# A change to a kernel

A Trainium2 kernel in raw Bass. Each change is traced through the code before it is run; then its result is given, and at the end why.

## The inputs

From the reference program:

~~~python
D_MODEL = 1024
BATCH = 1
SEQ = 512
DEPTH = 1
HEAD_DIM = 64
GROUP_WIDTH = D_MODEL // 4
MIX_WIDTH = 4 * GROUP_WIDTH
N_GROUP_HEADS = GROUP_WIDTH // HEAD_DIM
SHORT_CONV_K = 3
DSWA_CONFIGS = ((128, 1), (512, 4), (2048, 16))
POOL_WINDOWS = (2, 4, 8, 16)
POOL_GROUP = GROUP_WIDTH // len(POOL_WINDOWS)
ROPE_THETA = 500000.0
ROPE_DIM = HEAD_DIM // 4
Q_BLOCK = 128
MEM_LEN = 256
XA_HEADS = 4
XA_HEAD_DIM = D_MODEL // XA_HEADS
D_FF = ((8 * D_MODEL // 3 + 127) // 128) * 128
FFN_CONV_K = 3
RMS_EPS = 1e-6
NEG_INF = -1e30
FORGET_BIAS_INIT = 3.0
N_IN = 3 * GROUP_WIDTH + 3 * GROUP_WIDTH + 3 * GROUP_WIDTH + N_GROUP_HEADS + GROUP_WIDTH
N_MIXERS = 2
N_HYENA_LAYERS = (DEPTH + N_MIXERS - 1) // N_MIXERS
N_NA_LAYERS = DEPTH // N_MIXERS
GRID_W = 64
HY_SHORT_CONV = 3
HY_EMB_DIM = 33
HY_N_BANDS = (HY_EMB_DIM - 1) // 2
HY_FILTER_WIDTH = 64
HY_FAST_DECAY_PCT = 0.3
HY_SLOW_DECAY_PCT = 1.5
HY_DECAY_TARGET = 1e-2
NA_HEADS = 16
NA_KH = 8
NA_KW = 16
def setup_inputs(seed=0):
    out = dict(first_inputs(seed))
    for name, value in second_inputs(seed + 1).items():
        if name != "x":
            out[name + "_2"] = value
    return out
def setup_inputs(seed=0):
    import zlib
    import numpy as np
    out = dict(_drawn_inputs(seed))
    spreads = {}
    factors = {'b_forget': 64.0,
     'pool_scale': 5.553,
     'g_xa': 8.0,
     'g_mem': 8.0,
     'g_ffn': 3.406,
     'norm_mix_2': 3.19,
     'norm_ffn_2': 13.656,
     'norm_final_2': 23.158,
     'hy_b_in_2': 3.112,
     'hy_conv_b_2': 3.36,
     'hy_f_b1_2': 8.0,
     'hy_f_b2_2': 8.0,
     'hy_f_b3_2': 8.0,
     'hy_f_freq_2': 8.0,
     'hy_b_out_2': 27.577}
    for name, (base, spread) in spreads.items():
        noise = np.random.default_rng([zlib.crc32(name.encode()), seed]).standard_normal(out[name].shape)
        drawn = base * np.exp(spread * noise) if base else spread * noise
        out[name] = __import__('jax').numpy.asarray(drawn.astype(out[name].dtype))
    for name, factor in factors.items():
        out[name] = (out[name] * factor).astype(out[name].dtype)
    return out
~~~

## The kernel

This version passes the check below. Parts that the changes do not touch are left out, as marked.

~~~python
from contextlib import ExitStack
import concourse.bass as bass
import numpy as np
from concourse import mybir
F32 = mybir.dt.float32
F32R = mybir.dt.float32r
I32 = mybir.dt.int32
ACT = mybir.ActivationFunctionType
ALU = mybir.AluOpType
AX = mybir.AxisListType
P = 128
D = 1024
T = 512
M = 256
KT = D // P
NT = T // P
HD = 64
FF = 2816
FT = FF // P
FFN_GROUPS = (8, 8, 6)
# ... lines 21 to 28 left out
PI_IN = 3.1415925
HALF_PI = float(np.float32(np.pi / 2))
# ... lines 31 to 37 stand in the diff
n_pairs = 0
for name, pairs in SECTIONS:
    FIRST[name] = n_pairs
    n_pairs += pairs
PAIRS = n_pairs
VEC = {}
# ... lines 44 to 48 left out
    VEC[name] = n_cols
    n_cols += cols
VECS = n_cols
MLP_JOB = (2, 8, 12)
def program(nc, a):
    with ExitStack() as ctx:
        base = 16512
        def at(name, shape, dt, offset):
            return nc.alloc_sbuf_tensor_at(name, shape, dt, offset=base + offset)
        def sem(name):
            return ctx.enter_context(nc.semaphore(name))
        KB = 1024
        h = at("h", [P, KT, T], F32, 0)
        op_hi = [at("opA_hi", [P, KT, T], F32R, 16 * KB), at("opB_hi", [P, KT, T], F32R, 48 * KB)]
        op_lo = [at("opA_lo", [P, KT, T], F32R, 32 * KB), at("opB_lo", [P, KT, T], F32R, 64 * KB)]
# ... lines 64 to 67 left out
        vecs = at("vecs", [P, VECS], F32, o); o += 4 * ((VECS + 7) // 8 * 8)
        ident = at("ident", [P, P], F32, o); o += 512
        ones = at("ones", [P, P], F32, o); o += 512
        rstd = at("rstd", [P, T], F32, o); o += 2048
# ... lines 72 to 83 left out
        filter_norm = at("filter_norm", [P, 8], F32, o); o += 32
        gvec_first = at("gvec_first", [P, KT], F32, o); o += 32
        c1 = (o + 31) // 32 * 32
# ... lines 87 to 123 left out
        bias = at("bias", [P, T], F32, c2 + 8 * KB)
# ... lines 125 to 128 left out
        z_pad = at("z_pad", [P, 2, 2, 520], F32, c1)
        conv = at("conv", [P, 2, 2, T], F32, c1 + 9 * KB)
        s_feat = at("s_feat", [P, KT, T], F32, c1 + 18 * KB)
# ... lines 132 to 137 stand in the diff
        g_dram = nc.dram_tensor("g_dram", [2, 4, P, 2 * T], F32, kind="Internal").ap()
        x_in = [sem(f"x_in{i}") for i in range(4)]
        raw_in = [sem("raw_in0"), sem("raw_in1")]
        vecs_in, small_in, mem_in = sem("vecs_in"), sem("small_in"), sem("mem_in")
        tri_in, pool_in, late_in, mask_in, x_again = (sem(n) for n in (
            "tri_in", "pool_in", "late_in", "mask_in", "x_again"))
        g_out = [sem("g_out0"), sem("g_out1")]
        g_back = [sem("g_back0"), sem("g_back1")]
        hi_ready, lo_ready = sem("hi_ready"), sem("lo_ready")
        chunk_done, bank_read = sem("chunk_done"), sem("bank_read")
        made_ones = sem("made_ones")
        next_hi, next_lo, squared, summed = sem("next_hi"), sem("next_lo"), sem("squared"), sem("summed")
        norm_sum, norm_mean, norm_root, norm_rstd = sem("norm_sum"), sem("norm_mean"), sem("norm_root"), sem("norm_rstd")
# ... lines 151 to 161 left out
        bcast_done, bcast_read = sem("bcast_done"), sem("bcast_read")
        vt_done, vt_read = sem("vt_done"), sem("vt_read")
        gen_done, gen_exp, gen_taps, gen_abs, gen_fold, gen_hi, gen_lo = (sem(n) for n in (
            "gen_done", "gen_exp", "gen_taps", "gen_abs", "gen_fold", "gen_hi", "gen_lo"))
        decay_abs, fnorm_done, fnorm_read, g_staged = (sem(n) for n in ("decay_abs", "fnorm_done", "fnorm_read", "g_staged"))
        tapped, conved, gated, act_prod, act_hi, act_lo = (sem(n) for n in (
            "tapped", "conved", "gated", "act_prod", "act_hi", "act_lo"))
        hz_bias, hz_tap, hz_done = sem("hz_bias"), sem("hz_tap"), sem("hz_done")
        st_done, st_hi, st_lo = sem("st_done"), sem("st_hi"), sem("st_lo")
# ... lines 171 to 181 stand in the diff
            start, tiles = (SCORE_AT[u % 4], u % 4 + 1) if u < 32 else (M * (u % 4), M // P)
            return scores[:, start:start + tiles * P]
        class Steps:
            def __init__(self, eng, counter):
                self.eng, self.counter, self.n, self.origin = eng, counter, 0, None
            def link(self, ins):
                ins.then_inc(self.counter, 1)
                self.n += 1
                self.eng.wait_ge(self.counter, self.n if self.origin is None else self.origin + self.n)
            def start(self, i, per):
                self.origin, self.per, self.before = i * per, per, self.n
            def end(self, count):
                assert self.n - self.before == self.per, (self.n - self.before, self.per)
                self.origin, self.n = None, self.before + count * self.per
# ... lines 196 to 207 left out
        def _(pool):
# ... lines 209 to 250 left out
            pool.wait_ge(gen_exp, 16)
            pool.wait_ge(gen_done, 8)
# ... lines 253 to 258 stand in the diff
            def load_spectrum(n):
                pool.dma_start(g_spec[:, n % 2].rearrange("p a t -> p (a t)"), g_dram[n // 4, n % 4]).then_inc(g_back[n % 2], 16)
            load_spectrum(0)
            load_spectrum(1)
            for n in range(8):
                t = spec[:, n % 2]
                pool.wait_ge(spec_mul, n + 1)
# ... lines 266 to 270 left out
        def _(act):
            A = nc.scalar
            def split_hi(m, p, first=False):
                act.wait_ge(raw_in[p], 16 * m + 16)
                if not first:
                    act.wait_ge(chunk_done, 4 * m + (2 * p - 2))
                A.copy(w_hi[:, p, :], raw[:, p, :]).then_inc(hi_ready, 1)
            def split_after(g):
                if g + 2 < PAIRS:
                    split_hi((g + 2) // 2, g % 2)
# ... lines 281 to 396 left out
                if u == 15:
                    exp_unit(16)
# ... lines 399 to 404 stand in the diff
                        if gname:
                            if tile is None:
                                hi = op_hi[dst][:, bass.ds(d + j, 1), :].rearrange("p a t -> p (a t)")
                                g = (gvec_first[:, bass.ds(d + j, 1)] if gname == "gvec_first" else
                                     vecs[:, bass.ds(d + (VEC[gname] + j), 1)])
                            else:
                                hi = op_hi[dst][:, tile, :]
                                g = vec(gname, tile)
                            A.activation(hi, h[:, bass.ds(d + j, 1), :].rearrange("p a t -> p (a t)"), ACT.Copy,
                                         scale=g).then_inc(next_hi, 1)
                        A.activation(sq[:, j, :], h[:, bass.ds(d + j, 1), :].rearrange("p a t -> p (a t)"),
                                     ACT.Square).then_inc(squared, 1)
                        if gname == "gvec_first":
                            A.activation(sq_next[:, j, :], h[:, bass.ds(d + j, 1), :].rearrange("p a t -> p (a t)"), ACT.Square,
                                         scale=vecs[:, bass.ds(d + (VEC["g_final"] + j), 1)]).then_inc(squared_next, 1)
# ... lines 420 to 432 stand in the diff
                act.wait_ge(masked, 32 + u + 1)
                A.activation(unit_scores(32 + u), ps[:, 4 + u % 2, 0:M], ACT.Exp, scale=-1.0,
                             bias=low[:, u:u + 1], accum_out=total[:, u:u + 1]).then_inc(exped, 1)
# ... lines 436 to 452 left out
            def ffn_up(section, count, base_tiles, gated_only):
                with act.Fori(0, count // 2) as i:
                    for p in range(2):
                        m = FIRST[section] // 2 + i
# ... lines 457 to 475 stand in the diff
                    for p in range(2):
                        split_hi(FIRST[section] // 2 + i + 1, p)
            for g in range(3):
                ffn_up(f"up1_{g}", FFN_GROUPS[g], 8 * g, 0)
                if g < 2:
                    ffn_down(f"down1_{g}")
# ... lines 482 to 529 stand in the diff
                if g < 2:
                    ffn_down(f"down2_{g}")
# ... lines 532 to 538 left out
        def _(dve):
            V = nc.vector
            S = Steps(dve, vstep)
            def split_lo(m, p):
                dve.wait_ge(hi_ready, 2 * m + (p + 1))
                V.tensor_tensor(w_lo[:, p, :], raw[:, p, :], w_hi[:, p, :].bitcast(F32), ALU.subtract).then_inc(lo_ready, 1)
            def split_after(g):
                if g + 2 < PAIRS:
                    split_lo((g + 2) // 2, g % 2)
            def product(c):
                dve.wait_ge(chunk_done, c + 1)
# ... lines 550 to 564 left out
            def lo_part(out, src, hi):
                return V.tensor_tensor(out, src, hi.bitcast(F32), ALU.subtract)
# ... lines 567 to 829 left out
            def tail(first, gname, dst, isq, iop, bias_name=None, unroll=False):
                S.link(V.memset(acc[:], 0.0))
                if gname == "gvec_first":
                    S.link(V.memset(acc_next[:], 0.0))
                def one(m, p, d, n):
# ... lines 835 to 847 stand in the diff
                            dve.wait_ge(next_hi, n + (8 * iop + j + 1))
                            V.scalar_tensor_tensor(op_lo[dst][:, bass.ds(d + j, 1), :].rearrange("p a t -> p (a t)"), hd, g,
                                                   op_hi[dst][:, bass.ds(d + j, 1), :].rearrange("p a t -> p (a t)").bitcast(F32),
                                                   ALU.mult, ALU.subtract).then_inc(next_lo, 1)
                        dve.wait_ge(squared, n + (8 * isq + j + 1))
                        V.tensor_tensor(acc[:], acc[:], sq[:, j, :], ALU.add).then_inc(summed, 1)
                        dve.wait_ge(summed, n + (8 * isq + j + 1))
                        if gname == "gvec_first":
                            dve.wait_ge(squared_next, n + (j + 1))
                            V.tensor_tensor(acc_next[:], acc_next[:], sq_next[:, j, :], ALU.add).then_inc(summed_next, 1)
                            dve.wait_ge(summed_next, n + (j + 1))
# ... lines 859 to 871 stand in the diff
            dve.wait_ge(x_again, 16)
            tail("w_out", "g_xa", 0, 1, 1)
# ... lines 874 to 900 left out
            S.link(V.tensor_tensor(gvec_first[:], vec("g_final", 0, 8), vec("norm_mix_2", 0, 8), ALU.mult))
# ... lines 902 to 929 left out
            def down(section):
# ... lines 931 to 938 left out
                dve.wait_ge(bank_read, 2 * FIRST[section] + 8)
# ... lines 940 to 945 left out
            dve.wait_ge(norm_sum, 4)
# ... lines 947 to 955 stand in the diff
            dve.wait_ge(norm_rstd, 6)
            V.memset(z_pad[:, :, :, 0:1], 0.0)
            S.link(V.memset(z_pad[:, :, :, 1 + T:2 + T], 0.0))
            hy_pairs = FIRST["hy_in"]
            def hy_conv(i, p, finish):
                m = hy_pairs // 2 + i
                for j in range(2):
                    product(4 * m + (2 * p + j))
                    V.tensor_tensor(z_pad[:, p, j, 1:1 + T], ps[:, 2 * p + j, :], rstd[:], ALU.mult).then_inc(bank_read, 1)
                split_lo(m + 1, p)
                for j in range(2):
                    f = 4 * i + (2 * p + j)
                    dve.wait_ge(hz_tap, f + 1)
                    S.link(V.scalar_tensor_tensor(conv[:, p, j, :], z_pad[:, p, j, 0:T],
                                                  vecs[:, bass.ds(f + VEC["hy_conv"], 1)], conv[:, p, j, :], ALU.mult, ALU.add))
                    finish(j, V.scalar_tensor_tensor, z_pad[:, p, j, 2:2 + T], vecs[:, bass.ds(f + (VEC["hy_conv"] + 48), 1)],
                           conv[:, p, j, :])
            with dve.Fori(0, 4) as i:
                S.start(i, 8)
                for p in range(2):
                    def into_s(j, stt, z, w, c):
                        S.link(stt(c, z, w, c, ALU.mult, ALU.add))
                        if j == 1:
                            V.tensor_tensor(s_feat[:, bass.ds(2 * i + p, 1), :].rearrange("p a t -> p (a t)"), conv[:, p, 0, :],
# ... lines 980 to 1051 stand in the diff
                    for p in range(2):
                        m = FIRST[section] // 2 + i
                        n = 2 * i + (base_tiles + p)
                        for j in range(2):
                            product(4 * m + (2 * p + j))
                            V.tensor_tensor(z_pad[:, p, j, 0:T], ps[:, 2 * p + j, :], rstd[:], ALU.mult).then_inc(bank_read, 1)
                        split_lo(m + 1, p)
                        dve.wait_ge(bank_read, 4 * m + (2 * p + 2))
# ... lines 1060 to 1067 stand in the diff
                    down(f"down2_{g}")
            tail("down2_2", None, None, 5, None, unroll=True)
# ... lines 1070 to 1074 left out
        def _(pe):
            W = nc.tensor
            def weight(part, p, j, k):
                return part[:, p, j * CHUNK + k * P:j * CHUNK + (k + 1) * P]
            def passes(out, w, x, start, stop):
                W.matmul(out, w[0], x[0], start=start, stop=False)
                W.matmul(out, w[0], x[1], start=False, stop=False)
                return W.matmul(out, w[1], x[0], start=False, stop=stop)
            def pair_ready(g):
                pe.wait_ge(lo_ready, g + 1)
            def chunk(p, j, x, out, ks=range(KT), n_k=KT, operand=None, count=0):
                for k in ks:
                    if operand is not None:
                        pe.wait_ge(operand, count + k + 1)
# ... lines 1089 to 1108 stand in the diff
                            chunk_norms(c)
                for c in range(wide, 4):
                    p, j = c // 2, c % 2
                    if j == 0:
                        pe.wait_ge(lo_ready, 2 * m + p + 1)
# ... lines 1114 to 1120 stand in the diff
                        for j in range(2):
                            pe.wait_ge(bank_read, 4 * m + (2 * p + j - 3))
                            chunk(p, j, x, ps[:, 2 * p + j, :], range(n_k), n_k).then_inc(chunk_done, 1)
            X = [(op_hi[0], op_lo[0]), (op_hi[1], op_lo[1])]
            def norm_matmul(isq, bank=7):
                pe.wait_ge(summed, 8 * isq + 8)
                W.matmul(ps[:, bank, :], ones[:], acc[:], start=True, stop=True).then_inc(norm_sum, 1)
# ... lines 1128 to 1252 left out
            def keys_broadcast(s):
                pe.wait_ge(gen_taps, s)
# ... lines 1255 to 1273 stand in the diff
            pe.wait_ge(misc_read, 21)
            qk_unit(0)
            qk_unit(1)
            pe.wait_ge(mem_lo, KT)
            for u, (s, i) in enumerate(UNITS):
# ... lines 1279 to 1321 left out
                if i == 3 and n == 3:
# ... lines 1323 to 1325 left out
                        pe.wait_ge(vt_read, 4)
                    for t in range(4):
# ... lines 1328 to 1334 stand in the diff
            pe.wait_ge(pv_lo, 4)
            pe.wait_ge(bank_read, 2 * FIRST["w_out"])
# ... lines 1337 to 1386 left out
                    x_pv(u - 2)
            pe.wait_ge(pv_lo, 20)
# ... lines 1389 to 1409 stand in the diff
                        pair_ready(g)
                    pe.wait_ge(y_lo, 8 * half + 2 * q + 2)
                    for f in range(2):
# ... lines 1413 to 1425 stand in the diff
    pos = np.arange(T)
    n_fft = 2 * T
# ... lines 1428 to 1470 left out
def chunk_of(w, tile, n_k=KT):
# ... lines 1472 to 1474 left out
def kernel(**inputs):
# ... lines 1476 to 1478 left out
    const = constants()
# ... lines 1480 to 1487 stand in the diff
        for j in range(4):
            chunks.append(np.concatenate([const[part][j * P:(j + 1) * P] for part in ("inv_re", "inv_im")], axis=1))
# ... lines 1490 to 1500 left out
    def ffn(left, right, down):
        for g in range(3):
# ... lines 1503 to 1505 left out
            take(down[8 * g * P:(8 * g + FFN_GROUPS[g]) * P], range(8), FFN_GROUPS[g])
# ... lines 1507 to 1515 stand in the diff
    hy_cols = lambda x: by_tile(x)[:, hy_order]
    cols = {name: by_tile(v[name][0]) for name in ("g_mix", "g_xa", "g_mem", "g_ffn", "norm_mix_2", "norm_ffn_2", "pool_scale")}
    cols["g_final"] = by_tile(v["g_final"])
# ... lines 1519 to 1524 left out
    cols["hy_skip"] = by_tile(v["hy_skip_2"][0])
    cols["hy_b_out"] = by_tile(v["hy_b_out_2"][0])
# ... lines 1527 to 1529 left out
    vecs = np.concatenate([cols[name] for name in VEC], axis=1)
    pool_w = np.zeros((P, 2, P), np.float32)
    for i in range(4):
        at = 64 * (i % 2)
# ... lines 1534 to 1556 left out
~~~

## The check

Each version is built for the chip and then run in the instruction-level simulator with its race detector on. The run must end, and the outputs must be finite and agree with the reference within bounds. A version can fail by a data race, a semaphore race, a deadlock, NaN or inf, wrong values, a read of memory that it has not written, or a refusal by the build. The simulator fills memory that was never written with NaN and refuses most reads of bytes that still belong to an earlier tile.

## Change 1, to the kernel above

~~~diff
--- before.py
+++ after.py
@@ -31,7 +31,8 @@
 SECTIONS = [("w_in", 10), ("k_mem", 4), ("dft_g0", 2), ("v_mem", 4), ("dft_g1", 2), ("w_out", 4), ("xq", 4), ("xo", 4)]
 for g in range(3):
     SECTIONS += [(f"up1_{g}", FFN_GROUPS[g]), (f"down1_{g}", 4)]
-SECTIONS += [("hy_in", 12), ("dft_s0", 2), ("idft_0", 2), ("dft_s1", 2), ("idft_1", 2), ("hy_out", 4)]
+SECTIONS += [("hy_in", 12), ("dft_s0", 2), ("dft_s1a", 1), ("idft_0", 2), ("dft_s1b", 1), ("idft_1", 2),
+             ("hy_out", 4)]
 for g in range(3):
     SECTIONS += [(f"up2_{g}", FFN_GROUPS[g]), (f"down2_{g}", 4)]
 FIRST = {}
@@ -132,6 +133,7 @@
         x0_feat = at("x0_feat", [P, KT, T], F32, c1 + 34 * KB)
         g_spec = at("g_spec", [P, 2, 2, T], F32, c1 + 9 * KB)
         spec = at("spec", [P, 2, 4, T], F32, c1 + 50 * KB)
+        hy_tmp = at("hy_tmp", [P, 2, 2, T], F32, c1)
         sq_next = at("sq_next", [P, 2, T], F32, c1 + 18 * KB)
         acc_next = at("acc_next", [P, T], F32, c1 + 22 * KB)
         ps = ctx.enter_context(nc.psum_tensor("ps", [P, 8, T], F32))
@@ -171,11 +173,13 @@
         spec_mul, spec_sum, y_hi, y_lo = sem("spec_mul"), sem("spec_sum"), sem("y_hi"), sem("y_lo")
         squared_next, summed_next, gen_acc, acc_zero = sem("squared_next"), sem("summed_next"), sem("gen_acc"), sem("acc_zero")
         skip_s, hy_val, u_hi, u_lo = sem("skip_s"), sem("hy_val"), sem("u_hi"), sem("u_lo")
+        first_rstd, h2_scaled = sem("first_rstd"), sem("h2_scaled")
         h2_made, out_made, stored = sem("h2_made"), sem("out_made"), sem("stored")
         zeroed = sem("zeroed")
         block = ctx.enter_context(nc.Block())
         def vec(name, i=0, n=1):
             return vecs[:, VEC[name] + i:VEC[name] + i + n]
+        S_CHUNK = [2 * FIRST["dft_s0"] + j for j in range(4)] + [2 * FIRST[name] + j for name in ("dft_s1a", "dft_s1b") for j in range(2)]
         UNITS = [(s, i) for s in range(8) for i in range(NT)]
         SCORE_AT = [0, P, 3 * P, 6 * P]
         def unit_scores(u):
@@ -253,6 +257,13 @@
             pool.wait_ge(bcast_done, 4)
             pool.wait_ge(vt_done, 4)
             pool.dma_start(h[:], a["x_t"]).then_inc(x_again, 16)
+            pool.wait_ge(first_rstd, 1)
+            for k in range(KT):
+                nc.gpsimd.tensor_tensor(h[:, k, :], h[:, k, :], acc_next[:], ALU.mult).then_inc(h2_scaled, 1)
+            pool.wait_ge(h2_scaled, KT)
+            for k in range(KT):
+                nc.gpsimd.tensor_tensor(h[:, k, :], h[:, k, :], vec("g_final", k).to_broadcast([P, T]), ALU.mult
+                                        ).then_inc(h2_made, 1)
             for p in range(2):
                 pool.wait_ge(g_out[p], 64)
             pool.wait_ge(hz_done, 16)
@@ -399,6 +410,8 @@
             def tail(first, gname, dst, isq, iop, unroll=False):
                 def two(m, p, d, n):
                     for j in range(2):
+                        if j == 1 and p == 0 and not (unroll and 2 * m + 2 >= PAIRS):
+                            split_hi(m + 1, p)
                         act.wait_ge(bank_read, 4 * m + (2 * p + j + 1))
                         act.wait_ge(summed, n + (j - 1 + 8 * isq))
                         tile = d + j if isinstance(d, int) else None
@@ -420,13 +433,15 @@
                 if unroll:
                     for q in range(4):
                         two((FIRST[first] + q) // 2, q % 2, 2 * q, 2 * q)
-                        split_after(FIRST[first] + q)
+                        if q % 2:
+                            split_after(FIRST[first] + q)
                 else:
                     with act.Fori(0, 2) as i:
                         for p in range(2):
                             m = FIRST[first] // 2 + i
                             two(m, p, 4 * i + 2 * p, 4 * i + 2 * p)
-                            split_hi(m + 1, p)
+                            if p:
+                                split_hi(m + 1, p)
             tail("w_out", "g_xa", 0, 1, 1)
             root(2)
             def exp_x(u):
@@ -457,19 +472,20 @@
                         n = 2 * i + (base_tiles + p)
                         if not gated_only:
                             for j in range(2):
+                                if j == 1:
+                                    split_hi(m + 1, p)
                                 act.wait_ge(bank_read, 4 * m + (2 * p + j + 1))
                                 A.activation(conv[:, p, j, :], z_pad[:, p, j, 2:2 + T], ACT.Copy,
                                              scale=vecs[:, bass.ds(2 * i + (VEC["ffconv"] + 2 * 2 * FT + j * FT + base_tiles + p), 1)]
                                              ).then_inc(tapped, 1)
-                            split_hi(m + 1, p)
                             act.wait_ge(conved, n + 1)
                             A.activation(conv[:, p, 1, :], conv[:, p, 1, :], ACT.Silu).then_inc(gated, 1)
                         else:
-                            act.wait_ge(bank_read, 4 * m + (2 * p + 2))
+                            act.wait_ge(bank_read, 4 * m + (2 * p + 1))
                             A.activation(conv[:, p, 0, :], z_pad[:, p, 0, 0:T], ACT.Silu).then_inc(gated, 1)
                             split_hi(m + 1, p)
                         act.wait_ge(act_prod, n + (FT * gated_only + 1))
-                        A.copy(op_hi[1 - gated_only][:, bass.ds(2 * i + p, 1), :].rearrange("p a t -> p (a t)"),
+                        A.copy(op_hi[1][:, bass.ds(2 * i + p, 1), :].rearrange("p a t -> p (a t)"),
                                conv[:, p, 0, :] if not gated_only else conv[:, p, 1, :]).then_inc(act_hi, 1)
             def ffn_down(section):
                 with act.Fori(0, 2) as i:
@@ -482,48 +498,65 @@
             tail("down1_2", "gvec_first", 0, 3, 3, unroll=False)
             root(4)
             root(5)
-            with act.Fori(0, 6) as i:
+            def hy_taps(i, p):
+                m = FIRST["hy_in"] // 2 + i
+                for j in range(2):
+                    if j == 1:
+                        split_hi(m + 1, p)
+                    f = 4 * i + (2 * p + j)
+                    act.wait_ge(bank_read, 4 * m + (2 * p + j + 1))
+                    A.activation(z_pad[:, p, j, 1:1 + T], z_pad[:, p, j, 1:1 + T], ACT.Identity,
+                                 bias=vecs[:, bass.ds(f + VEC["hy_b_in"], 1)]).then_inc(hz_bias, 1)
+                    act.wait_ge(hz_bias, f + 1)
+                    A.activation(conv[:, p, j, :], z_pad[:, p, j, 1:1 + T], ACT.Identity,
+                                 scale=vecs[:, bass.ds(f + (VEC["hy_conv"] + 24), 1)],
+                                 bias=vecs[:, bass.ds(f + VEC["hy_conv_b"], 1)]).then_inc(hz_tap, 1)
+            with act.Fori(0, 4) as i:
                 for p in range(2):
-                    m = FIRST["hy_in"] // 2 + i
-                    for j in range(2):
-                        f = 4 * i + (2 * p + j)
-                        act.wait_ge(bank_read, 4 * m + (2 * p + j + 1))
-                        A.activation(z_pad[:, p, j, 1:1 + T], z_pad[:, p, j, 1:1 + T], ACT.Identity,
-                                     bias=vecs[:, bass.ds(f + VEC["hy_b_in"], 1)]).then_inc(hz_bias, 1)
-                        act.wait_ge(hz_bias, f + 1)
-                        A.activation(conv[:, p, j, :], z_pad[:, p, j, 1:1 + T], ACT.Identity,
-                                     scale=vecs[:, bass.ds(f + (VEC["hy_conv"] + 24), 1)],
-                                     bias=vecs[:, bass.ds(f + VEC["hy_conv_b"], 1)]).then_inc(hz_tap, 1)
-                    split_hi(m + 1, p)
-            for n in range(8):
-                act.wait_ge(st_done, n + 1)
-                A.copy(op_hi[0][:, n, :], ps[:, 4 + n % 4, :]).then_inc(st_hi, 1)
-            for half in range(2):
-                for j in range(4):
-                    n = 4 * half + j
-                    for r in range(2):
-                        act.wait_ge(spec_sum, 2 * n + r + 1)
-                        if half == 1:
-                            act.wait_ge(chunk_done, 2 * FIRST["idft_0"] + 4)
-                        A.copy(op_hi[1][:, 2 * j + r, :], spec[:, n % 2, 2 * r, :]).then_inc(y_hi, 1)
-                    if j % 2:
-                        split_after(FIRST[f"dft_s{half}"] + j // 2)
-                split_after(FIRST[f"idft_{half}"])
-                act.wait_ge(y_lo, 8 * half + 8)
-                def skip(c):
-                    if c % 4 >= 2:
-                        act.wait_ge(hy_val, c - 1)
-                    A.activation(spec[:, c % 2, 0, :], s_feat[:, c, :], ACT.Copy, scale=vec("hy_skip", c)).then_inc(skip_s, 1)
-                skip(4 * half)
-                skip(4 * half + 1)
-                split_after(FIRST[f"idft_{half}"] + 1)
-                for t in range(4):
-                    c = 4 * half + t
+                    hy_taps(i, p)
+            for q in range(4):
+                hy_taps(4 + q // 2, q % 2)
+                for n in (2 * q, 2 * q + 1):
+                    act.wait_ge(st_done, n + 1)
+                    A.copy(op_hi[1][:, n, :], ps[:, 4 + n % 4, :]).then_inc(st_hi, 1)
+            def spectrum_hi(n):
+                if n == 4:
+                    act.wait_ge(chunk_done, 2 * FIRST["idft_0"] + 4)
+                for r in range(2):
+                    act.wait_ge(spec_sum, 2 * n + r + 1)
+                    A.copy(op_hi[0][:, 2 * (n % 4) + r, :], spec[:, n % 2, 2 * r, :]).then_inc(y_hi, 1)
+            def skip(c):
+                if c >= 2:
+                    act.wait_ge(hy_val, c - 1)
+                A.activation(hy_tmp[:, c % 2, 0, :], s_feat[:, c, :], ACT.Copy, scale=vec("hy_skip", c)).then_inc(skip_s, 1)
+            def hyena_out_hi(half):
+                for c in range(4 * half, 4 * half + 4):
                     act.wait_ge(hy_val, c + 1)
-                    A.copy(op_hi[0][:, c, :], spec[:, c % 2, 1, :]).then_inc(u_hi, 1)
-                    if t < 2:
+                    A.copy(op_hi[1][:, c, :], hy_tmp[:, c % 2, 1, :]).then_inc(u_hi, 1)
+                    if c + 2 < 8:
                         skip(c + 2)
-            tail("hy_out", "norm_ffn_2", 1, 4, 4)
+            s0, s1a, i0, s1b, i1 = (FIRST[name] for name in ("dft_s0", "dft_s1a", "idft_0", "dft_s1b", "idft_1"))
+            spectrum_hi(0)
+            split_after(s0)
+            spectrum_hi(1)
+            spectrum_hi(2)
+            split_after(s0 + 1)
+            spectrum_hi(3)
+            split_after(s1a)
+            skip(0)
+            skip(1)
+            split_after(i0)
+            spectrum_hi(4)
+            spectrum_hi(5)
+            split_after(i0 + 1)
+            hyena_out_hi(0)
+            spectrum_hi(6)
+            split_after(s1b)
+            spectrum_hi(7)
+            split_after(i1)
+            hyena_out_hi(1)
+            split_after(i1 + 1)
+            tail("hy_out", "norm_ffn_2", 0, 4, 4)
             root(6)
             for g in range(3):
                 ffn_up(f"up2_{g}", FFN_GROUPS[g], 8 * g, 1)
@@ -835,13 +868,15 @@
                     for j in range(2):
                         product(4 * m + (2 * p + j))
                         hd = h[:, bass.ds(d + j, 1), :].rearrange("p a t -> p (a t)")
+                        if iop == 4:
+                            dve.wait_ge(h2_made, KT)
                         if bias_name:
                             V.scalar_tensor_tensor(hd, ps[:, 2 * p + j, :], vecs[:, bass.ds(d + (VEC[bias_name] + j), 1)], hd,
                                                    ALU.add, ALU.add).then_inc(bank_read, 1)
                         else:
                             V.tensor_tensor(hd, ps[:, 2 * p + j, :], hd, ALU.add).then_inc(bank_read, 1)
-                    for j in range(2):
-                        hd = h[:, bass.ds(d + j, 1), :].rearrange("p a t -> p (a t)")
+                        if j == 1 and p == 0 and not (unroll and 2 * m + 2 >= PAIRS):
+                            split_lo(m + 1, p)
                         if gname:
                             g = (gvec_first[:, bass.ds(d + j, 1)] if gname == "gvec_first" else
                                  vecs[:, bass.ds(d + (VEC[gname] + j), 1)])
@@ -859,13 +894,15 @@
                 if unroll:
                     for q in range(4):
                         one((FIRST[first] + q) // 2, q % 2, 2 * q, 2 * q)
-                        split_after(FIRST[first] + q)
+                        if q % 2:
+                            split_after(FIRST[first] + q)
                 else:
                     with dve.Fori(0, 2) as i:
                         for p in range(2):
                             m = FIRST[first] // 2 + i
                             one(m, p, 4 * i + 2 * p, 4 * i + 2 * p)
-                            split_lo(m + 1, p)
+                            if p:
+                                split_lo(m + 1, p)
             def norm(i):
                 dve.wait_ge(norm_sum, i - 1)
                 finish_norm(i, ps[:, 7, :])
@@ -947,9 +984,8 @@
             S.link(V.tensor_tensor(mean[:], ps[:, 6, :], rstd[:], ALU.mult))
             S.link(V.tensor_tensor(mean[:], mean[:], rstd[:], ALU.mult))
             V.tensor_scalar(mean[:], mean[:], 1.0 / D, EPS, ALU.mult, ALU.add).then_inc(norm_mean, 1)
-            for k in range(KT):
-                V.scalar_tensor_tensor(h[:, k, :], h[:, k, :], vec("g_final", k), rstd[:], ALU.mult, ALU.mult).then_inc(h2_made, 1)
-            dve.wait_ge(h2_made, KT)
+            S.link(V.tensor_copy(acc_next[:], rstd[:]))
+            V.engine_nop().then_inc(first_rstd, 1)
             dve.wait_ge(norm_root, 6)
             S.link(V.reciprocal(mean[:], mean[:]))
             V.tensor_tensor(rstd[:], rstd[:], mean[:], ALU.mult).then_inc(norm_rstd, 1)
@@ -980,72 +1016,83 @@
                                             conv[:, p, 1, :], ALU.mult).then_inc(hz_done, 1)
                     hy_conv(i, p, into_s)
                 S.end(4)
-            with dve.Fori(0, 2) as i:
-                S.start(i, 4)
-                for p in range(2):
-                    def into_x0(j, stt, z, w, c):
-                        stt(x0_feat[:, bass.ds(4 * i + (2 * p + j), 1), :].rearrange("p a t -> p (a t)"), z, w, c, ALU.mult,
-                            ALU.add).then_inc(hz_done, 1)
-                    hy_conv(i + 4, p, into_x0)
-                S.end(2)
-            for n in range(8):
-                dve.wait_ge(st_hi, n + 1)
-                lo_part(op_lo[0][:, n, :], ps[:, 4 + n % 4, :], op_hi[0][:, n, :]).then_inc(st_lo, 1)
+            for q in range(4):
+                def into_x0(j, stt, z, w, c):
+                    stt(x0_feat[:, 2 * q + j, :], z, w, c, ALU.mult, ALU.add).then_inc(hz_done, 1)
+                hy_conv(4 + q // 2, q % 2, into_x0)
+                for n in (2 * q, 2 * q + 1):
+                    dve.wait_ge(st_hi, n + 1)
+                    lo_part(op_lo[1][:, n, :], ps[:, 4 + n % 4, :], op_hi[1][:, n, :]).then_inc(st_lo, 1)
+            def spectrum_products(n):
+                b = 2 * (n % 2)
+                c = S_CHUNK[n]
+                product(c)
+                dve.wait_ge(g_back[n % 2], 16 * (n // 2 + 1))
+                if n >= 2:
+                    dve.wait_ge(y_hi, 2 * n - 2)
+                    dve.wait_ge(y_lo, 2 * n - 2)
+                gr, gi, t = g_spec[:, n % 2, 0, :], g_spec[:, n % 2, 1, :], spec[:, n % 2]
+                V.tensor_tensor(t[:, 0, :], ps[:, b, :], gr, ALU.mult)
+                V.tensor_tensor(t[:, 1, :], ps[:, b + 1, :], gi, ALU.mult)
+                V.tensor_tensor(t[:, 2, :], ps[:, b, :], gi, ALU.mult)
+                V.tensor_tensor(t[:, 3, :], ps[:, b + 1, :], gr, ALU.mult).then_inc(bank_read, 1)
+                dve.wait_ge(bank_read, c + 1)
+                if n % 4 == 0:
+                    S.link(V.tensor_copy(t[0:1, 2, :], t[0:1, 1, :]))
+                    V.memset(t[0:1, 3, :], 0.0)
+                    S.link(V.memset(t[0:1, 1, :], 0.0))
+                V.engine_nop().then_inc(spec_mul, 1)
             def spectrum_lo(n):
-                j = n % 4
                 for r in range(2):
                     dve.wait_ge(y_hi, 2 * n + r + 1)
-                    lo_part(op_lo[1][:, 2 * j + r, :], spec[:, n % 2, 2 * r, :], op_hi[1][:, 2 * j + r, :]).then_inc(y_lo, 1)
-            for half in range(2):
-                for j in range(4):
-                    c = 2 * FIRST[f"dft_s{half}"] + j
-                    b = 2 * (j % 2)
-                    n = 4 * half + j
-                    product(c)
-                    dve.wait_ge(g_back[n % 2], 16 * (n // 2 + 1))
-                    if n >= 2:
-                        dve.wait_ge(y_hi, 2 * n - 2)
-                        dve.wait_ge(y_lo, 2 * n - 2)
-                    if half and j < 2:
-                        dve.wait_ge(u_hi, 4)
-                        dve.wait_ge(u_lo, 4)
-                    gr, gi, t = g_spec[:, n % 2, 0, :], g_spec[:, n % 2, 1, :], spec[:, n % 2]
-                    V.tensor_tensor(t[:, 0, :], ps[:, b, :], gr, ALU.mult)
-                    V.tensor_tensor(t[:, 1, :], ps[:, b + 1, :], gi, ALU.mult)
-                    V.tensor_tensor(t[:, 2, :], ps[:, b, :], gi, ALU.mult)
-                    V.tensor_tensor(t[:, 3, :], ps[:, b + 1, :], gr, ALU.mult).then_inc(bank_read, 1)
-                    dve.wait_ge(bank_read, c + 1)
-                    if j == 0:
-                        S.link(V.tensor_copy(t[0:1, 2, :], t[0:1, 1, :]))
-                        V.memset(t[0:1, 3, :], 0.0)
-                        S.link(V.memset(t[0:1, 1, :], 0.0))
-                    V.engine_nop().then_inc(spec_mul, 1)
-                    if j:
-                        spectrum_lo(n - 1)
-                    if j % 2:
-                        split_after(FIRST[f"dft_s{half}"] + j // 2)
-                spectrum_lo(4 * half + 3)
-                split_after(FIRST[f"idft_{half}"])
-                split_after(FIRST[f"idft_{half}"] + 1)
+                    lo_part(op_lo[0][:, 2 * (n % 4) + r, :], spec[:, n % 2, 2 * r, :], op_hi[0][:, 2 * (n % 4) + r, :]
+                            ).then_inc(y_lo, 1)
+            def hyena_out(half):
+                dve.wait_ge(chunk_done, 2 * FIRST[f"idft_{half}"] + 4)
+                def low_of(c):
+                    dve.wait_ge(u_hi, c + 1)
+                    lo_part(op_lo[1][:, c, :], hy_tmp[:, c % 2, 1, :], op_hi[1][:, c, :]).then_inc(u_lo, 1)
+                    dve.wait_ge(u_lo, c + 1)
                 for t in range(4):
                     c = 4 * half + t
-                    dve.wait_ge(chunk_done, 2 * FIRST[f"idft_{half}"] + 4)
                     dve.wait_ge(skip_s, c + 1)
-                    if t >= 2:
-                        dve.wait_ge(u_hi, c - 1)
-                    y = spec[:, c % 2, 1, :]
-                    V.scalar_tensor_tensor(y, ps[:, t, :], filter_norm[:, c:c + 1], spec[:, c % 2, 0, :], ALU.mult,
+                    y = hy_tmp[:, c % 2, 1, :]
+                    V.scalar_tensor_tensor(y, ps[:, 4 + t, :], filter_norm[:, c:c + 1], hy_tmp[:, c % 2, 0, :], ALU.mult,
                                            ALU.add).then_inc(bank_read, 1)
                     dve.wait_ge(bank_read, 2 * FIRST[f"idft_{half}"] + t + 1)
                     V.tensor_tensor(y, y, x0_feat[:, c, :], ALU.mult).then_inc(hy_val, 1)
                     if t:
-                        dve.wait_ge(u_hi, c)
-                        lo_part(op_lo[0][:, c - 1, :], spec[:, (c - 1) % 2, 1, :], op_hi[0][:, c - 1, :]).then_inc(u_lo, 1)
-                        dve.wait_ge(u_lo, c)
-                c = 4 * half + 3
-                dve.wait_ge(u_hi, c + 1)
-                lo_part(op_lo[0][:, c, :], spec[:, c % 2, 1, :], op_hi[0][:, c, :]).then_inc(u_lo, 1)
-            tail("hy_out", "norm_ffn_2", 1, 4, 4, bias_name="hy_b_out")
+                        low_of(c - 1)
+                low_of(4 * half + 3)
+            s0, s1a, i0, s1b, i1 = (FIRST[name] for name in ("dft_s0", "dft_s1a", "idft_0", "dft_s1b", "idft_1"))
+            spectrum_products(0)
+            spectrum_products(1)
+            spectrum_lo(0)
+            split_after(s0)
+            spectrum_lo(1)
+            spectrum_products(2)
+            spectrum_products(3)
+            spectrum_lo(2)
+            split_after(s0 + 1)
+            spectrum_lo(3)
+            spectrum_products(4)
+            spectrum_products(5)
+            split_after(s1a)
+            split_after(i0)
+            dve.wait_ge(chunk_done, 2 * i0 + 4)
+            spectrum_lo(4)
+            spectrum_lo(5)
+            split_after(i0 + 1)
+            hyena_out(0)
+            spectrum_products(6)
+            spectrum_products(7)
+            spectrum_lo(6)
+            split_after(s1b)
+            spectrum_lo(7)
+            split_after(i1)
+            hyena_out(1)
+            split_after(i1 + 1)
+            tail("hy_out", "norm_ffn_2", 0, 4, 4, bias_name="hy_b_out")
             norm(6)
             def gate_up(section, count, base_tiles):
                 with dve.Fori(0, count // 2) as i:
@@ -1060,8 +1107,8 @@
                         dve.wait_ge(gated, n + (FT + 1))
                         V.tensor_tensor(conv[:, p, 1, :], conv[:, p, 0, :], z_pad[:, p, 1, 0:T], ALU.mult).then_inc(act_prod, 1)
                         dve.wait_ge(act_hi, n + (FT + 1))
-                        lo_part(op_lo[0][:, bass.ds(2 * i + p, 1), :].rearrange("p a t -> p (a t)"), conv[:, p, 1, :],
-                                op_hi[0][:, bass.ds(2 * i + p, 1), :].rearrange("p a t -> p (a t)")).then_inc(act_lo, 1)
+                        lo_part(op_lo[1][:, bass.ds(2 * i + p, 1), :].rearrange("p a t -> p (a t)"), conv[:, p, 1, :],
+                                op_hi[1][:, bass.ds(2 * i + p, 1), :].rearrange("p a t -> p (a t)")).then_inc(act_lo, 1)
             for g in range(3):
                 gate_up(f"up2_{g}", FFN_GROUPS[g], 8 * g)
                 if g < 2:
@@ -1089,20 +1136,20 @@
                     last = passes(out, (weight(w_hi, p, j, k), weight(w_lo, p, j, k)), (x[0][:, k, :], x[1][:, k, :]),
                                   k == 0, k == n_k - 1)
                 return last
-            def gemm(section, x, n_k=KT, operand=None, count=0, norms=(), wide=2):
+            def gemm(section, x, n_k=KT, operand=None, count=0, norms=(), wide=2, late=2, pairs=None, free=None):
                 def chunk_norms(at_chunk):
                     for c, which in norms:
                         if c == at_chunk:
                             norm_matmul(which)
                 m = FIRST[section] // 2
-                early = n_k - 2 if wide == 2 else n_k // 2
+                early = n_k - late
                 for part in (range(early), range(early, n_k)):
                     for c in range(wide):
                         p, j = c // 2, c % 2
                         if part[0] == 0:
                             if j == 0:
                                 pe.wait_ge(lo_ready, 2 * m + p + 1)
-                            pe.wait_ge(bank_read, 4 * m + c - 3)
+                            pe.wait_ge(bank_read, 4 * m + c - 3 if free is None else free)
                         last = chunk(p, j, x, ps[:, c, :], part, n_k, operand if c == 0 else None, count)
                         if part[0]:
                             last.then_inc(chunk_done, 1)
@@ -1114,7 +1161,7 @@
                     pe.wait_ge(bank_read, 4 * m + c - 3)
                     chunk(p, j, x, ps[:, c, :], range(n_k), n_k).then_inc(chunk_done, 1)
                     chunk_norms(c)
-                with pe.Fori(1, dict(SECTIONS)[section] // 2) as i:
+                with pe.Fori(1, (dict(SECTIONS)[section] if pairs is None else pairs) // 2) as i:
                     m = FIRST[section] // 2 + i
                     for p in range(2):
                         pe.wait_ge(lo_ready, 2 * m + (p + 1))
@@ -1255,19 +1302,17 @@
                 if s == 4:
                     pe.wait_ge(bank_read, 2 * FIRST["dft_g0"] + 4)
                 W.matmul(ps[:, 3, :], ident[0:4, s - 4:s - 3].to_broadcast([4, P]), c_row[:], start=True, stop=True).then_inc(bcast_done, 1)
-            def transform(section, x):
-                for j in range(4):
-                    g = FIRST[section] + j // 2
-                    c = 2 * FIRST[section] + j
+            def transform(tiles, chunks, x, before):
+                for j, c in zip(tiles, chunks):
+                    g = c // 2
                     if j % 2 == 0:
                         pair_ready(g)
-                    pe.wait_ge(bank_read, c - 1)
+                    pe.wait_ge(bank_read, c - before + 1)
                     for r in range(2):
                         for n in range(NT):
-                            t = x(j, n)
                             last = passes(ps[:, 2 * (j % 2) + r, :],
                                           (weight(w_hi, g % 2, j % 2, 4 * r + n), weight(w_lo, g % 2, j % 2, 4 * r + n)),
-                                          t, n == 0, n == NT - 1)
+                                          x(j, n), n == 0, n == NT - 1)
                     last.then_inc(chunk_done, 1)
             pe.wait_ge(roped, 4)
             pe.wait_ge(bank_read, 20)
@@ -1328,7 +1373,9 @@
                         last = W.matmul(ps[:, 3, t:t + 1], acc[:, t * P:(t + 1) * P], ones[:, 0:1], start=True, stop=True)
                     last.then_inc(fnorm_done, 1)
                     pe.wait_ge(fnorm_read, half + 1)
-                    transform(f"dft_g{half}", lambda j, n: (op_hi[0][:, 4 * (j // 2) + n, :], op_lo[0][:, 4 * (j // 2) + n, :]))
+                    first = 2 * FIRST[f"dft_g{half}"]
+                    transform(range(4), range(first, first + 4),
+                              lambda j, n: (op_hi[0][:, 4 * (j // 2) + n, :], op_lo[0][:, 4 * (j // 2) + n, :]), 2)
                     if half == 0:
                         keys_broadcast(4)
             pe.wait_ge(mix_lo, 4)
@@ -1389,21 +1436,35 @@
             gemm("xo", X[1])
             for g in range(3):
                 gemm(f"up1_{g}", X[0], operand=next_lo if g == 0 else None, count=16, norms=[(0, 2)] if g == 0 else ())
-                gemm(f"down1_{g}", X[1], n_k=FFN_GROUPS[g], operand=act_lo, count=8 * g)
-            gemm("hy_in", X[0], operand=next_lo, count=24, norms=[(0, 3)])
-            for n in range(8):
-                half, t = n // 4, n % 4
-                if n >= 4:
-                    pe.wait_ge(st_lo, n - 3)
-                for c in range(4):
-                    if t == 0:
-                        pe.wait_ge(hz_done, 4 * half + c + 1)
-                    last = W.transpose(ps[:, 4 + n % 4, c * P:(c + 1) * P], s_feat[:, 4 * half + c, t * P:(t + 1) * P], ident[:])
-                last.then_inc(st_done, 1)
-            for half in range(2):
-                pe.wait_ge(st_lo, 4 * half + 4)
-                transform(f"dft_s{half}", lambda j, n: (op_hi[0][:, 4 * half + n, :], op_lo[0][:, 4 * half + n, :]))
-                pe.wait_ge(bank_read, 2 * FIRST[f"idft_{half}"])
+                gemm(f"down1_{g}", X[1], n_k=FFN_GROUPS[g], operand=act_lo, count=8 * g, wide=4)
+            gemm("hy_in", X[0], operand=next_lo, count=24, norms=[(0, 3)], pairs=8)
+            for q in range(4):
+                g = FIRST["hy_in"] + 8 + q
+                pair_ready(g)
+                for j in range(2):
+                    c = 2 * g + j
+                    pe.wait_ge(bank_read, c - 3)
+                    chunk(g % 2, j, X[0], ps[:, c % 4, :]).then_inc(chunk_done, 1)
+                    n = 2 * q + j
+                    half, t = n // 4, n % 4
+                    pe.wait_ge(norm_rstd, 6)
+                    if n >= 4:
+                        pe.wait_ge(st_lo, n - 3)
+                    pe.wait_ge(hz_done, 4 * half + 4)
+                    for c in range(4):
+                        last = W.transpose(ps[:, 4 + n % 4, c * P:(c + 1) * P], s_feat[:, 4 * half + c, t * P:(t + 1) * P],
+                                           ident[:])
+                    last.then_inc(st_done, 1)
+            def forward_s(half, tiles, before):
+                if tiles[0] == 0:
+                    pe.wait_ge(st_lo, 4 * half + 4)
+                transform(tiles, [S_CHUNK[4 * half + j] for j in tiles],
+                          lambda j, n: (op_hi[1][:, 4 * half + n, :], op_lo[1][:, 4 * half + n, :]), before)
+            def inverse(half):
+                if half:
+                    pe.wait_ge(bank_read, 2 * FIRST["idft_0"] + 4)
+                else:
+                    pe.wait_ge(st_lo, 8)
                 for q in range(4):
                     g = FIRST[f"idft_{half}"] + q // 2
                     if q % 2 == 0:
@@ -1413,13 +1474,18 @@
                         at_f = slice((q % 2) * CHUNK + f * T, (q % 2) * CHUNK + (f + 1) * T)
                         for c in range(4):
                             cs = slice(c * P, (c + 1) * P)
-                            last = passes(ps[:, c, :], (op_hi[1][:, 2 * q + f, cs], op_lo[1][:, 2 * q + f, cs]),
+                            last = passes(ps[:, 4 + c, :], (op_hi[0][:, 2 * q + f, cs], op_lo[0][:, 2 * q + f, cs]),
                                           (w_hi[:, g % 2, at_f], w_lo[:, g % 2, at_f]), q == f == 0, q == 3 and f == 1)
                     last.then_inc(chunk_done, 1)
-            gemm("hy_out", X[0], operand=u_lo, count=0, wide=4)
+            forward_s(0, (0, 1, 2, 3), 2)
+            forward_s(1, (0, 1), 2)
+            inverse(0)
+            forward_s(1, (2, 3), 6)
+            inverse(1)
+            gemm("hy_out", X[1], operand=u_lo, wide=4, late=4, free=S_CHUNK[7] + 1)
             for g in range(3):
-                gemm(f"up2_{g}", X[1], operand=next_lo if g == 0 else None, count=32, norms=[(0, 4)] if g == 0 else ())
-                gemm(f"down2_{g}", X[0], n_k=FFN_GROUPS[g], operand=act_lo, count=FT + 8 * g)
+                gemm(f"up2_{g}", X[0], operand=next_lo if g == 0 else None, count=32, norms=[(0, 4)] if g == 0 else ())
+                gemm(f"down2_{g}", X[1], n_k=FFN_GROUPS[g], operand=act_lo, count=FT + 8 * g, wide=4)
             norm_matmul(5)
 def constants():
     f64 = np.float64
@@ -1480,8 +1546,8 @@
     chunks = []
     def take(w, tiles, n_k=KT):
         chunks.extend(chunk_of(w, i, n_k) for i in tiles)
-    def forward():
-        for j in range(4):
+    def forward(tiles=range(4)):
+        for j in tiles:
             both = [const[part][:, j * P:(j + 1) * P].reshape(NT, P, P).transpose(1, 0, 2).reshape(P, NT * P) for part in ("re", "im")]
             chunks.append(np.concatenate(both, axis=1))
     def inverse():
@@ -1507,9 +1573,11 @@
     ffn(v["w_up"][0][:, :FF], v["w_up"][0][:, FF:], v["w_down"][0])
     hy_order = [t for i in range(8) for t in (16 + i, 8 + i)] + list(range(8))
     take(v["hy_w_in_2"][0], hy_order)
-    for _ in range(2):
-        forward()
-        inverse()
+    forward()
+    forward((0, 1))
+    inverse()
+    forward((2, 3))
+    inverse()
     take(v["hy_w_out_2"][0], range(8))
     ffn(v["ffn_w_gate_2"][0], v["ffn_w_up_2"][0], v["ffn_w_down_2"][0])
     weights = np.stack(chunks).reshape(PAIRS, 2, P, CHUNK).transpose(0, 2, 1, 3).reshape(PAIRS, P, 2 * CHUNK)
~~~

### Trace

1. The diff, hunk by hunk.
 - SECTIONS: `dft_s1` becomes `dft_s1a` and `dft_s1b`, one pair each, around `idft_0`.
 - Buffers: `hy_tmp` [P,2,2,T] F32 at `c1` (8192 bytes).
 - Semaphores `first_rstd`, `h2_scaled`; table `S_CHUNK`.
 - Pool: scales `h` by `acc_next`, then by `g_final`.
 - ACT and DVE tails: the p=0 weight split moves to j=1; the DVE loops merge.
 - ACT ffn_up: earlier split, and products always go to `op_hi[1]`.
 - ACT Hyena section: reordered; `op[0]` and `op[1]` exchange roles.
 - DVE norm 5: copies `rstd` to `acc_next` in place of scaling `h`.
 - DVE Hyena section: `spectrum_products`, `hyena_out`, and waits on `h2_made` in the tail.
 - PE: `gemm` gains `late`, `pairs`, `free`; `transform` takes tiles; down sections become wide=4.
 - Host: weight order follows the sections.

2. Weight order. From `s0` the pairs run s0, s0+1, s1a, i0, i0+1, s1b, i1, i1+1, hy_out. The host emits `forward()`, `forward((0, 1))`, `inverse()`, `forward((2, 3))`, `inverse()`, so 4, 2, 4, 2, 4 chunks: it matches. All earlier sections have even counts, so s1a is even, i0 odd, s1b odd, i1 even. `transform` and `inverse` both select by `g % 2`, and chunk parity is `c % 2`; no slot is confused.

3. Do the splits run in order without a cycle? `split_after(g)` makes pair g+2 and waits `chunk_done` 2g+2. ACT calls it for s0, s0+1, s1a, i0, i0+1, s1b, i1, i1+1, and DVE in the same order. PE in idft_0 needs pairs i0 and i0+1, made after s0+1 and s1a, and y_lo up to 8, from `spectrum_lo(3)`, which DVE issues before `spectrum_products(4)`. DVE then stops at `chunk_done, 2 * i0 + 4`, and every input of those four chunks already exists. hy_out's second pair comes from `split_after(i1 + 1)`, after `hyena_out(1)`, which needs only idft_1. Nothing circular appears here.

4. Banks. `forward_s(1, (2, 3), 6)`: c = S_CHUNK[6] waits `bank_read` c-5, meaning that S_CHUNK[4] = c-6 has been read, the last user of banks 0 and 1. The next tile waits one more, for S_CHUNK[5]. hy_out takes `free=S_CHUNK[7] + 1`, so banks 0-3 are read out. Inverse banks 4-7: half 0 waits `st_lo, 8`; half 1 waits `bank_read` 2*i0+4, after the four `hyena_out(0)` reads. Transposes into bank 4+n%4 wait `norm_rstd, 6` and, from n=4, `st_lo, n - 3`. Those waits cover each reuse.

5. Transposes inside hy_in. At q=2, n=4 needs st_lo 1, which DVE gives at q=0 after both chunks of q=0; n=0 needs hz_done 4 and n=4 needs hz_done 8, from the first loop's eight s features. ACT's `hy_taps` split waits for the second chunk, which PE issues after the first transpose; its conditions do not depend on that split. It advances.

6. `hy_tmp` shares bytes with `z_pad` (8320 bytes from c1). Can `skip(0)` overwrite z_pad while DVE still reads it? ACT reaches it after `spec_sum` 8, by Pool, and Pool passed `pool.wait_ge(hz_done, 16)` first. That orders all conv reads before it. Within hyena_out, `low_of(c - 1)` waits u_hi and u_lo before slot (c - 1)%2 comes round, and `skip(c)` waits `hy_val, c - 1`. For FFN 2, DVE has waited u_hi 8 before it rewrites z_pad. These bytes are protected.

7. Operand swap. st writes `op_hi[1]` while hy_in reads X[0]; u writes tiles 0-3 of op[1] while dft_s1b reads tiles 4-7, and tiles 4-7 only after idft_1. `spectrum_hi(4)` waits idft_0's chunks before overwriting op[0]. Consistent.

8. Merged tails: in the g_xa tail, ACT's `next_hi` follows DVE's `bank_read`, so DVE reads `hd` after its own add. At j=1 ACT waits summed n+8*isq, which DVE raises at j=0 of that step or earlier. The p=0 split waits chunks 4m and 4m+1 only. Safe.

9. Pool operands. `h`, `acc_next` and `g_final` lie in SBUF, legal for GpSimd. `pool.wait_ge(first_rstd, 1)` follows `S.link(V.tensor_copy(acc_next[:], rstd[:]))`, so the copy has completed before Pool reads it. The second pass waits `h2_scaled, KT`; the tail waits `h2_made, KT`. The writes of `h` are ordered.

10. How long must `acc_next` live? Pool reads it in eight instructions, until h2_scaled is 8. `acc_next` is at c1 + 22 KB, 2 KB long. `s_feat` is at c1 + 18 KB with 2 KB tiles, so `s_feat[:, 2, :]` is c1 + 22 KB to c1 + 24 KB: exactly the same bytes.

11. Who writes tile 2? DVE, in `with dve.Fori(0, 4) as i`, `into_s` writes `s_feat[:, bass.ds(2 * i + p, 1), :]`; i=1, p=0 gives tile 2. Does DVE wait for Pool first? After raising first_rstd its waits are norm_root 6, norm_rstd 6, then chunk_done (PE), hi_ready and hz_tap (ACT) and vstep. PE needs lo_ready, bank_read, next_lo, summed and summed_next; ACT needs norm_mean, raw_in, chunk_done, bank_read and hz_bias. The printed waits on h2_made stand in the tail under `if iop == 4`, and h2_scaled is awaited only by Pool itself. The raw-weight loader's lines are left out; nothing printed ties it to Pool's scaling.

12. Could the removed code have covered this? The old DVE line scaled `h` by `rstd[:]` itself and waited `h2_made, KT` before continuing. `acc_next` was then dead after norm_sum 4, before any s_feat write. Both the local read and `dve.wait_ge(h2_made, KT)` are gone at that place. The Trainium skill's overview says that engines run in parallel and synchronize only through semaphores. Timing may put Pool's eight products well before the second hy_in trip, but no edge orders Pool's read before DVE's overwrite.

13. Weighing: semaphore counts, banks, weight order and aliases elsewhere close. One unordered pair remains: Pool reading `acc_next` against DVE writing `s_feat[:, 2, :]`. A detector that follows semaphore order should report it as a data race, first at i=1, p=0. If Pool also lost the race in time, h would scale wrongly, but the missing edge is met first. The remaining doubt is the omitted loader lines, or a detector that sees only overlap in time.

Verdict before the run: it fails with a data race (chance of passing: 13 in 100).

### Result

The version failed with a data race.

~~~text
RaceCondition: Single-core race (core 0)
WRITE(s_feat_118) without proper synchronization with prior op READ(acc_next_124) which is Pool instruction #71, but this WRITE is only synchronized with Pool instructions through #58.
Prior Instruction I-283 :  PL TensorTensor out=[dt.float32@h_49_set+3584:[[4096, 128], [1, 512]]] in=[dt.float32@h_49_set+3584:[[4096, 128], [1, 512]], dt.float32@acc_next_124_set:[[512, 128], [1, 512]]] op=AluOpType.mult  update:S[h2_scaled]++1
Current Instruction I-4491 : DVE TensorTensor out=[dt.float32@s_feat_118_set:R[DVE_tmp_4498][[4096, 128], [1, 512]]] in=[dt.float32@conv_117_set:[[2048, 128], [1, 512]], dt.float32@conv_117_set+512:[[2048, 128], [1, 512]]] op=AluOpType.mult  update:S[hz_done]++1
~~~

## Trying a fix

Steps 10 to 12 already found this fault. The prior READ is Pool's I-283 on `acc_next`, at `h` offset 3584; the current WRITE is DVE's I-4491 into `s_feat`, which shares its bytes in tile 2. The repair tried here orders that write after `h2_scaled` reaches `KT`; a wait at the write still lets the convolution before it overlap Pool.

~~~diff
--- before.py
+++ after.py
@@ -1013,4 +1013,5 @@
                         S.link(stt(c, z, w, c, ALU.mult, ALU.add))
                         if j == 1:
+                            dve.wait_ge(h2_scaled, KT)
                             V.tensor_tensor(s_feat[:, bass.ds(2 * i + p, 1), :].rearrange("p a t -> p (a t)"), conv[:, p, 0, :],
                                             conv[:, p, 1, :], ALU.mult).then_inc(hz_done, 1)
~~~

All eight reads of `acc_next` raise `h2_scaled`, so the new wait covers them before any `s_feat` tile is written. Pool needs only `first_rstd`, which DVE raises before the loop, so no cycle arises. The count is never exceeded or reset, and repeating the wait in the loop is harmless. No bytes are added. The remaining risk is a second fault later in the reordered Hyena section or in FFN 2, which this message stopped too early to show. Chance of passing: 82 in 100.

The patched version passed the check.

The pass confirms that no cycle or second fault was hidden; it was not run on a chip. The wait cures the fault and keeps the scaling on Pool. Only tile 2 shares bytes, so holding tiles 0 and 1 too gives up some overlap with Pool. The printed waits ahead of `first_rstd` in Pool's queue, on `gen_exp`, `gen_done`, `bcast_done` and `vt_done`, make no cycle: Pool passes them before it issues the load that raises `x_again`, and DVE waits for `x_again` before its tails.

## Why change 1 failed

The deciding rule, from the message and the Trainium skill's architecture page, is that engines run in parallel and only semaphores order them. Before the change DVE scaled `h` itself from `rstd[:]`, so Pool did not read `acc_next` for it, and DVE's wait on `h2_made` stood ahead of hy_in. A chip lacks the edge too: a late Pool would scale `h` by wrong numbers. How often that would happen was not measured.

The trace in hindsight. Steps 10 and 11 decided it: the shared bytes, then the absent DVE wait.

Step 3 is false in "which needs only idft_1": `hyena_out(1)` also waits `skip_s` 5 to 8 and `u_hi` 5 to 8 from ACT. No deadlock follows from that, as the patched version's pass shows.

Step 12's "dead after norm_sum 4" rests on a left-out norm matmul.

The result settles step 13's doubts: no omitted loader line orders the pair, and the detector flags the missing order. The trace named no second fault, and none showed in the patched version.

To carry over. When a computation moves to another engine, check for each operand that the new engine reads what next overwrites its bytes, under any name, and which wait orders that write after the new engine's last read.
